# A change to a kernel

A Trainium2 kernel in raw Bass. Each change is traced through the code before it is run; then its result is given, and at the end why.

## The inputs

From the reference program:

~~~python
D_MODEL = 1024
BATCH = 1
SEQ = 256
DEPTH = 2
CHUNK = 64
Q_BLOCK = 128
NORM_EPS = 1e-6
MAX_STREAM_OFFSET = 4096
GDN_HEADS = 8
GDN_DK = 128
GDN_DV = 128
CONV_WIDTH = 4
GDN_QKV = 2 * GDN_HEADS * GDN_DK + GDN_HEADS * GDN_DV
GDN_Z = GDN_HEADS * GDN_DV
MLA_HEADS = 8
MLA_Q_LORA = 384
MLA_KV_LORA = 256
MLA_NOPE = 128
MLA_ROPE = 64
MLA_V = 128
MLA_QK_DIM = MLA_NOPE + MLA_ROPE
ROPE_BASE = 10000.0
D_FF = 4 * D_MODEL
N_BRANCHES = 2
PROJ_SIZES = (GDN_QKV, GDN_Z, GDN_HEADS, GDN_HEADS, MLA_Q_LORA, MLA_KV_LORA, MLA_ROPE, N_BRANCHES * D_MODEL)
PROJ_WIDTH = GDN_QKV + GDN_Z + 2 * GDN_HEADS + MLA_Q_LORA + MLA_KV_LORA + MLA_ROPE + N_BRANCHES * D_MODEL
kernel_name = "hybrid_gdn_mla_sandwich_trunk"
~~~

The reference program's inputs, by name, type and shape:

~~~text
x: float32 [1, 256, 1024]
positions: int32 [1, 256]
w_in: float32 [2, 1024, 6864]
conv_w: float32 [2, 4, 3072]
A_log: float32 [2, 8]
dt_bias: float32 [2, 8]
gdn_norm_w: float32 [2, 128]
q_a_norm_w: float32 [2, 384]
w_uq: float32 [2, 384, 1536]
kv_a_norm_w: float32 [2, 256]
w_ukv: float32 [2, 256, 2048]
w_branch_a: float32 [2, 1024, 1024]
w_branch_b: float32 [2, 1024, 1024]
w_out: float32 [2, 1024, 1024]
pre_mix_norm_w: float32 [2, 1024]
post_mix_norm_w: float32 [2, 1024]
pre_ffn_norm_w: float32 [2, 1024]
post_ffn_norm_w: float32 [2, 1024]
w_ff1: float32 [2, 1024, 4096]
w_ff2: float32 [2, 4096, 1024]
~~~

## The kernel

This version passes the check below. Parts that the changes do not touch are left out, as marked.

~~~python
from contextlib import ExitStack
import math
import numpy as np
import concourse.bass as bass
from concourse import mybir
F32 = mybir.dt.float32
F32R = mybir.dt.float32r
I32 = mybir.dt.int32
ALU = mybir.AluOpType
ACT = mybir.ActivationFunctionType
AX = mybir.AxisListType.X
P = 128
DEPTH, D, S = 2, 1024, 256
KD = D // P
NT = S // P
H, DK = 8, 128
ROPE, QL, KVL = 64, 384, 256
KQ, KKV = QL // P, KVL // P
EPS = 1e-6
CHUNK = 64
QKV = 3 * H * DK
# ... lines 22 to 25 left out
RING = 4
SIZES = [2 ** i for i in range(1, 7)]
PRE_MIX, POST_MIX, PRE_FFN, POST_FFN, CONV = 0, KD, 2 * KD, 3 * KD, 4 * KD
QA = CONV + 4 * (QKV // P)
KVA = QA + KQ
GDN = KVA + KKV
ALOG = GDN + 1
DTB = ALOG + H
NPRM = DTB + H
C_ID, C_UT, C_NEG, C_M1, C_LV, C_ONE, C_PERM, C_AM, C_FREQ = 0, 128, 256, 384, 512, 896, 1024, 1152, 1408
# ... lines 36 to 43 stand in the diff
            n += pieces
    return jobs, int(n)
JOBS, NPIECE = jobs_of_a_layer()
# ... lines 47 to 53 stand in the diff
def steps_through(n, job=False):
    if job:
        return sum(len(p) for _, _, p in JOBS[:n + 1])
# ... lines 57 to 59 left out
NSTEP = steps_through(NJOB - 1, job=True)
def evacs_through(j):
# ... lines 62 to 68 stand in the diff
        flush()
        if after:
            late.append((after, i))
    def flush():
        o.extend(late)
        late.clear()
    for i in range(4):
# ... lines 76 to 78 left out
        o.append(("conv", i))
        if i == 1:
# ... lines 81 to 123 stand in the diff
        if n < 4:
            job("z", n)
# ... lines 126 to 142 left out
    for i in range(4):
        job("yb", i, "hsplit")
# ... lines 145 to 161 stand in the diff
    with ExitStack() as ctx:
        base = [((nc.sbuf_base + 31) // 32) * 32]
# ... lines 164 to 173 left out
        xT = keep("xT", [P, KD, S])
# ... lines 175 to 177 left out
        cst = keep("cst", [P, NCST])
        prm_all = keep("prm_all", [P, DEPTH, NPRM])
        prm = keep("prm", [P, NPRM])
        cosT = keep("cosT", [P, S])
        sinT = keep("sinT", [P, S])
        sq = [keep(f"sq{i}", [P, 512]) for i in range(2)]
        rn = [keep(f"rn{i}", [P, 512]) for i in range(2)]
        ab_all = keep("ab_all", [P, DEPTH, KD * 16])
        ab_hi = keep("ab_hi", [P, KD * 16], F32R)
        ab_lo = keep("ab_lo", [P, KD * 16], F32R)
        sm = keep("sm", [P, 14, 32])
# ... lines 189 to 198 left out
        uh = ph("uh", [P, KD, S], 0, F32R)
# ... lines 200 to 205 left out
        DT = ph("DT", [P, 4, 4, P], 52)
        LT = ph("LT", [P, 4, 4, P], 60)
# ... lines 208 to 212 left out
        krx = ph("krx", [P, S], 81)
        kra = ph("kra", [P, S], 82)
        rl = ph("rl", [P, S], 83)
        latT = ph("latT", [P, 5, S], 84)
# ... lines 217 to 220 left out
        kn = ph("kn", [P, H, S], 111)
        kr = ph("kr", [P, S], 119)
        krz = ph("krz", [P, 2, S], 84)
        vt = ph("vt", [P, NT, H, DK], 120)
        utmp = ph("utmp", [P, KD, S], 99)
        usq = ph("usq", [P, KD, S], 107)
        abT = ph("abT", [16, S], 116)
        X = ph("X", [P, 4, 4, P], 52)
        PB = ph("PB", [P, 4, 4, 64], 32)
        qd = ph("qd", [P, H, P], 36)
# ... lines 231 to 247 left out
        fuh = ph("fuh", [P, KD, S], 0, F32R)
        ful = ph("ful", [P, KD, S], 8, F32R)
        yT = ph("yT", [P, KD, S], 120)
        futmp = ph("futmp", [P, KD, S], 16)
        fusq = ph("fusq", [P, KD, S], 24)
# ... lines 253 to 255 left out
        pos_i = ph("pos_i", [P, S], 0, I32)
        ang = ph("ang", [P, 4, S], 8)
        dense = [psum(f"dense{i}") for i in range(3)]
        side = [psum(f"side{i}") for i in range(5)]
# ... lines 260 to 263 left out
        ones = cst[:, C_ONE:C_ONE + P]
        perm = cst[:, C_PERM:C_PERM + P]
        amask = cst[:, C_AM:C_AM + S]
        def over_heads(ap, n):
            return ap.rearrange("p (a w) -> p a w", a=1).broadcast_to([P, n, ap.shape[1]])
        def along(ap, w):
            return ap.rearrange("p (n a) -> p n a", a=1).broadcast_to([P, ap.shape[1], w])
# ... lines 271 to 277 stand in the diff
        rises_per_layer = {}
        def signal(name, rises):
# ... lines 280 to 286 stand in the diff
        ab_split_lo, ab_mm, ab_z, ab_abs = (signal("ab_split_lo", 1), signal("ab_mm", 1), signal("ab_z", 2), signal("ab_abs", 1))
        ab_ex, ab_w, ab_ln, ab_rc = (signal("ab_ex", 1), signal("ab_w", 2), signal("ab_ln", 1), signal("ab_rc", 1))
        ab_sp, ab_a, ab_g, gc_mm = (signal("ab_sp", 3), signal("ab_a", 2), signal("ab_g", 1), signal("gc_mm", 1))
        gc_copied, gc_exp, conv_mid, silu_done = (signal("gc_copied", 3), signal("gc_exp", 2), signal("conv_mid", 72), signal("silu_done", 12))
# ... lines 291 to 297 stand in the diff
        x1_mask, x1_xt, x1_mm, x1_out = (signal("x1_mask", 4), signal("x1_xt", 4), signal("x1_mm", 4), signal("x1_out", 4))
        lv_p, lv_p_out, lv_v = (signal("lv_p", 24), signal("lv_p_out", 24), signal("lv_v", 24))
# ... lines 300 to 304 left out
        on_hi, on_lo, qr_mm, qr_b = (signal("on_hi", 4), signal("on_lo", 4), signal("qr_mm", 2), signal("qr_b", 4))
        qr_out, sc_mm, sm_mask, sm_max = (signal("qr_out", 2), signal("sc_mm", 6), signal("sm_mask", 6), signal("sm_max", 6))
# ... lines 307 to 313 stand in the diff
        def due(l, s, n):
            return l * rises_per_layer[s.name] + n
# ... lines 316 to 323 left out
        def piece_width(n):
            kind = next(k for k, _, p in JOBS if n in p)
            return KQ * 256 if kind == "uq" else PIECE
        def splits_wanted(j):
# ... lines 328 to 342 stand in the diff
                for s in range(RING):
                    sp.wait_ge(lo_ready, i * RING + s + 1)
                    sp.dma_start(raw[s][:], w_in[i * RING + s]).then_inc(loaded[s], 16)
            sp.wait_ge(x_by_pool, due(DEPTH, x_by_pool, 2))
            sp.wait_ge(x_by_dve, due(DEPTH, x_by_dve, 2))
            sp.dma_start(out, xT[:]).then_inc(s_out, 16)
            sp.wait_ge(s_out, 16)
        @block.tensor
        def _(pe):
            mm = nc.tensor.matmul
# ... lines 353 to 378 left out
            def job(l, j):
# ... lines 380 to 390 left out
                elif kind in ("ya", "yb", "out"):
                    a_, b_ = {"ya": (oh, ol), "yb": (ah, al), "out": (hh, hl)}[kind]
# ... lines 393 to 403 left out
                elif kind == "uq":
                    n = pieces[0]
                    piece(l, n)
                    if i == 0:
                        pe.wait_ge(lat_lo, due(l, lat_lo, 2))
                    r = chunk_products(bank, n, KKV, KQ, 256, lath, latl, True, True, KQ)
                    r.then_inc(steps_done, 1)
                elif kind == "kn":
                    n = pieces[0]
                    piece(l, n)
                    for c in range(2):
                        for k in range(KKV):
                            ws = slice(k * 512 + ((i % 2) * 2 + c) * P, k * 512 + ((i % 2) * 2 + c + 1) * P)
                            o_ = bank[:, c * S:(c + 1) * S]
                            mm(o_, whi[n % RING][:, ws], lath[:, k, :], start=(k == 0), stop=False)
# ... lines 419 to 421 left out
                elif kind == "vt":
# ... lines 423 to 425 left out
                    for k in range(KKV):
                        a_, b_ = lath[:, k, t * P:(t + 1) * P], latl[:, k, t * P:(t + 1) * P]
# ... lines 428 to 440 left out
                elif kind == "ff2":
                    for h_, n in enumerate(pieces):
                        piece(l, n)
                        if i == 0:
# ... lines 445 to 451 stand in the diff
                        pe.wait_ge(squared, due(l, squared, 4 * w + c // 2 + 1))
                    r = mm(side[0][:, 0:S], ones, q_[:, c, :], start=(c == 0), stop=(c == KD - 1))
                r.then_inc(sumsq, 1)
            def ab(l, _):
                pe.wait_ge(ab_split_lo, due(l, ab_split_lo, 1))
# ... lines 457 to 464 left out
            def logits(l, _):
# ... lines 466 to 498 left out
            def nrm(l, i):
# ... lines 500 to 505 left out
                mm(side[1 + 2 * (i % 2)][:], ones, sq[i % 2][:], start=True, stop=True).then_inc(nrm_mm, 1)
            def latn(l, i):
                if i == 0:
                    pe.wait_ge(vtrans_out, due(l, vtrans_out, 4))
                    pe.wait_ge(lat_sq, due(l, lat_sq, 1))
# ... lines 511 to 519 stand in the diff
                        r = mm(side[4][:, 0:S], ones, sq_q[:, e * S:(e + 1) * S], start=(e == 0), stop=(e == 2))
                    r.then_inc(lat_mm, 1)
            def ktrans(l, half):
                pe.wait_ge(nrm_out, due(l, nrm_out, 6 + 2 * half))
                if half == 0:
                    pe.wait_ge(dec_eg, due(l, dec_eg, 1))
# ... lines 526 to 528 left out
            def decay(l, g):
                b_ = 2 * (g % 2)
                if g == 0:
                    pe.wait_ge(nrm_out, due(l, nrm_out, 8))
                    pe.wait_ge(dec_eg, due(l, dec_eg, 2))
                elif g == 1:
                    pe.wait_ge(ktrans_out, due(l, ktrans_out, 2))
                else:
                    pe.wait_ge(dec_out, due(l, dec_out, 2 * (g - 1)))
                for e, h in enumerate(heads_of(g)):
                    cols = slice(e * P, (e + 1) * P)
                    ts_ = slice(g // 2 * P, (g // 2 + 1) * P)
                    mm(side[b_][:, cols], kT[:, h, ts_], kT[:, h, ts_], start=True, stop=True)
                    r = mm(side[b_ + 1][:, cols], kT[:, h, ts_], qT[:, h, ts_], start=True, stop=True)
                r.then_inc(dec_mm, 1)
# ... lines 544 to 638 left out
            def tr(l, n):
# ... lines 640 to 645 left out
            def pv(l, n):
# ... lines 647 to 650 left out
                for e, h in enumerate(hs):
                    o_ = side[3 + n % 2][:, e * P:(e + 1) * P]
                    for kt in range(qt + 1):
# ... lines 654 to 667 stand in the diff
                for what, n in ORDER:
                    if what in do:
                        do[what](l, n)
        @block.scalar
        def _(act):
            A = nc.scalar.activation
            def copy(o_, i_):
                return A(o_, i_, ACT.Copy)
            def split_hi(l, n):
                s = n % RING
                w = piece_width(n)
                act.wait_ge(loaded[s], (l * (NPIECE // RING) + n // RING + 1) * 16)
                act.wait_ge(steps_done, l * NSTEP + steps_through(n - RING) + RING)
                copy(whi[s][:, 0:w], raw[s][:, 0:w]).then_inc(hi_ready, 1)
            def rsqrt(l, rises, n, out_, in_, scale, bias_exp):
# ... lines 683 to 705 stand in the diff
                act.wait_ge(ab_abs, due(l, ab_abs, 1))
                A(sm[:, 2, :], sm[:, 1, :], ACT.Exp, scale=-1.0).then_inc(ab_ex, 1)
                act.wait_ge(ab_w, due(l, ab_w, 1))
                A(sm[:, 4, :], sm[:, 3, :], ACT.Ln).then_inc(ab_ln, 1)
                act.wait_ge(ab_sp, due(l, ab_sp, 3))
                A(sm[:, 8, :].rearrange("p (t n) -> p t n", t=NT)[:, :, 8:16],
                  sm[:, 7, :].rearrange("p (t n) -> p t n", t=NT)[:, :, 8:16], ACT.Exp, scale=-1.0).then_inc(ab_a, 1)
# ... lines 713 to 719 stand in the diff
                if kind in ("v", "q", "k"):
                    n = j
                    dst, chunk0 = conv_place(n)
                    for c in range(2):
                        x_ = A(dst[:, 2 * (n % 4) + c, :], bank[:, c * S:(c + 1) * S], ACT.Identity,
                               scale=prm[:, CONV + 3 * (QKV // P) + chunk0 + c:CONV + 3 * (QKV // P) + chunk0 + c + 1])
                    x_.then_inc(tap0, 1)
                    if n >= 2:
                        act.wait_ge(conv_mid, due(l, conv_mid, 6 * (n - 1)))
                    copy(cb[n % 2][:], bank[:]).then_inc(act_evac, 1)
# ... lines 730 to 740 stand in the diff
                elif kind == "kn":
                    copy(kn[:, pair, :], bank[:]).then_inc(act_evac, 1)
                elif kind == "vt":
                    h0 = 4 * (i // 2)
                    copy(vt[:, i % 2, h0:h0 + 4, :], bank[:]).then_inc(act_evac, 1)
                elif kind == "z":
                    if i == 0:
# ... lines 748 to 757 stand in the diff
                A(dst, dst, ACT.Silu).then_inc(silu_done, 1)
            def vtrans(l, i):
                t, half = i // 2, i % 2
                act.wait_ge(vtrans_mm, due(l, vtrans_mm, i + 1))
                copy(vtok[:, t, 4 * half:4 * half + 4, :], side[3 + i % 2][:]).then_inc(vtrans_out, 1)
            def lnexp(l, i):
                nc.scalar.preload_act_table_set("natural_log_exp_and_others")
                if i == 0:
# ... lines 766 to 792 stand in the diff
                copy(X[:, g], side[g][:]).then_inc(x1_out, 1)
            def lvT(l, i):
                act.wait_ge(lv_t, due(l, lv_t, i + 1))
                copy(XT[:, i % 4], side[i % 4][:]).then_inc(lv_t_out, 1)
            def t_st(l, half):
                act.wait_ge(t_stm, due(l, t_stm, half + 1))
                copy(st[:, 4 * half:4 * half + 4, :], side[2 + half][:]).then_inc(t_sto, 1)
            def t_o(l, half):
# ... lines 801 to 804 left out
            def onrm(l, i):
# ... lines 806 to 809 left out
            def osplit(l, i):
# ... lines 811 to 815 left out
            def tr(l, n):
# ... lines 817 to 820 left out
            def pv(l, n):
# ... lines 822 to 825 left out
            def sig(l, _):
                nc.scalar.preload_act_table(ACT.Sigmoid)
                act.wait_ge(dve_evac, l * NDVE_EVAC + evacs_through(FIRST["gate"] + 7)[1])
                flat = gates[:].rearrange("p b c s -> p (b c s)")
                for i in range(4):
                    part = flat[:, i * 1024:(i + 1) * 1024]
                    A(part, part, ACT.Sigmoid).then_inc(sig_done, 1)
                nc.scalar.preload_act_table_set("natural_log_exp_and_others")
            def hsplit(l, i):
                act.wait_ge(h_sum, due(l, h_sum, i + 1))
                copy(hh[:, 2 * i:2 * i + 2, :], hA[:, 2 * i:2 * i + 2, :]).then_inc(h_hi, 1)
            def post(l, w):
                act.wait_ge(y_mm, due(l, y_mm, 4 * w + 4))
                rsqrt(l, y_r, w, rn[0][:, 0:S], side[1][:, 0:S], 1.0 / D, 0.0)
# ... lines 840 to 853 stand in the diff
                    for p_ in pieces:
                        split_hi(l, p_)
# ... lines 856 to 858 left out
        def _(dve):
            V = nc.vector
            TT, TS, STT = V.tensor_tensor, V.tensor_scalar, V.scalar_tensor_tensor
            dve.sem_inc(lo_ready, RING)
            dve.sem_inc(x_by_dve, 2)
            def f32(ap):
                return ap.bitcast(F32)
            def split_lo(l, n):
                s = n % RING
                w = piece_width(n)
                dve.wait_ge(hi_ready, l * NPIECE + n + 1)
                TT(wlo[s][:, 0:w], raw[s][:, 0:w], f32(whi[s][:, 0:w]), ALU.subtract).then_inc(lo_ready, 1)
# ... lines 871 to 900 stand in the diff
            def logits(l, _):
                by_t = lambda n: sm[:, n, :].rearrange("p (t n) -> p t n", t=NT)
# ... lines 903 to 905 left out
                TT(by_t(0)[:, :, 0:8], raw_[:, :, 0:8], over_t(prm[:, DTB:DTB + H]), ALU.add).then_inc(ab_z, 1)
                TS(by_t(0)[:, :, 8:16], raw_[:, :, 8:16], -1.0, None, ALU.mult).then_inc(ab_z, 1)
# ... lines 908 to 930 left out
            def conv(l, n):
# ... lines 932 to 934 left out
                for back in range(1, 4):
                    for c in range(2):
                        m = 2 * (back - 1) + c
                        y_, x_ = dst[:, 2 * (n % 4) + c, back:], cb[n % 2][:, c, 0:S - back]
                        if back > 1:
                            dve.wait_ge(conv_mid, due(l, conv_mid, 6 * n + m - 1))
                        STT(y_, x_, col(CONV + (3 - back) * (QKV // P) + chunk0 + c), y_, ALU.mult,
                            ALU.add).then_inc(conv_mid, 1)
            def dt(l, g):
                dve.wait_ge(dt_mm, due(l, dt_mm, g + 1))
                dve.wait_ge(dt_fut, due(l, dt_fut, g + 1))
                TT(DT[:, g], heads4(side[g % 3][:]), DT[:, g], ALU.add).then_inc(dt_arg, 1)
            def nrm(l, i):
# ... lines 948 to 962 stand in the diff
                    dve.wait_ge(kr_mm, due(l, kr_mm, 1))
                    TT(kr[:], side[4][:, S:2 * S], sinT[:], ALU.mult).then_inc(kr_b, 1)
                    TT(kra[:], krx[:], cosT[:], ALU.mult).then_inc(kr_b, 1)
                    dve.wait_ge(kr_b, due(l, kr_b, 2))
                    TT(kr[:], kr[:], kra[:], ALU.add).then_inc(kr_b, 1)
                    dve.wait_ge(kr_b, due(l, kr_b, 3))
                    for e in range(2):
                        TS(krz[:, e, :], kr[:], cst[:, C_FREQ + 2 + e:C_FREQ + 3 + e], None, ALU.mult).then_inc(kr_out, 1)
            def qrope(l, i):
                q_ = qr[:, 2 * i:2 * i + 2, :]
# ... lines 973 to 988 left out
            def decay(l, g):
                b_ = 2 * (g % 2)
                dve.wait_ge(dec_mm, due(l, dec_mm, g + 1))
                dve.wait_ge(dec_exp, due(l, dec_exp, g + 1))
                for e, h in enumerate(heads_of(g)):
                    beta = sm[:, 8, 16 * (g // 2) + 8 + h:16 * (g // 2) + 9 + h]
                    x_ = STT(LT[:, g, e, :], side[b_][:, e * P:(e + 1) * P], beta, DT[:, g, e, :], ALU.mult, ALU.mult)
                x_.then_inc(dec_out, 1)
                TT(AT[:, g], heads4(side[b_ + 1][:]), DT[:, g], ALU.mult).then_inc(dec_out, 1)
# ... lines 998 to 1050 left out
            def pv(l, n):
# ... lines 1052 to 1057 left out
            def job(l, j):
                kind, i, _ = JOBS[j]
                bank = dense[j % 3]
                if kind in EVAC_BY_ACT:
                    return
                dve.wait_ge(steps_done, products_done(l, j))
                pair = slice(2 * (i % 4), 2 * (i % 4) + 2)
                b2 = bank[:].rearrange("p (c s) -> p c s", c=2)
                if kind == "gate":
                    V.tensor_copy(gates[:, i // 4, pair, :], b2).then_inc(dve_evac, 1)
# ... lines 1068 to 1073 stand in the diff
                    for c in range(2):
                        x_ = TS(yT[:, 2 * i + c, :], bank[:, c * S:(c + 1) * S], col((POST_FFN if w else POST_MIX) + 2 * i + c),
                                None, ALU.mult)
                    x_.then_inc(dve_evac, 1)
                elif kind == "yb":
                    TT(hB[i % 2][:].rearrange("p (c s) -> p c s", c=2), b2, gates[:, 1, pair, :],
                       ALU.mult).then_inc(dve_evac, 1)
                    dve.wait_ge(dve_evac, l * NDVE_EVAC + evacs_through(j)[1])
                    TT(hA[:, pair, :], hA[:, pair, :], hB[i % 2][:].rearrange("p (c s) -> p c s", c=2),
                       ALU.add).then_inc(h_sum, 1)
                elif kind == "ff1":
                    TS(fr[i % 4][:], bank[:], 0.0, None, ALU.max).then_inc(dve_evac, 1)
# ... lines 1086 to 1089 left out
            def post(l, w):
                dve.wait_ge(y_r, due(l, y_r, 2 * w + 2))
                dve.wait_ge(dve_evac, l * NDVE_EVAC + evacs_through(FIRST["ff2" if w else "out"] + 3)[1])
                def times_norm(c):
                    pair = slice(2 * c, 2 * c + 2)
                    TT(yT[:, pair, :], yT[:, pair, :], over_heads(rn[0][:, 0:S], 2), ALU.mult).then_inc(y_scaled, 1)
                for c in (0, 2):
# ... lines 1097 to 1099 left out
                    pair = slice(2 * c + 2, 2 * c + 4)
                    TT(xT[:, pair, :], xT[:, pair, :], yT[:, pair, :], ALU.add).then_inc(x_by_dve, 1)
            def fsplit(l, i):
# ... lines 1103 to 1114 stand in the diff
                ins.then_inc(s_trig, 1)
                dve.wait_ge(s_trig, n_[0])
# ... lines 1117 to 1124 left out
            for dst, shift, add in ((0, 0.25, 0.5 * math.pi), (1, 0.0, 0.0)):
# ... lines 1126 to 1130 left out
                step(STT(A_(dst), A_(3), -t3, A_(dst), ALU.mult, ALU.add))
                step(TS(A_(dst), A_(dst), add, None, ALU.add))
# ... lines 1133 to 1138 stand in the diff
                        split_lo(l, p_)
                    if what in do:
                        do[what](l, n)
        @block.gpsimd
        def _(pool):
            G = nc.gpsimd.tensor_tensor
            def nrm(l, i):
# ... lines 1146 to 1149 left out
                G(sq[i % 2][:], src, src, ALU.mult).then_inc(nrm_sq, 1)
            def dt(l, g):
# ... lines 1152 to 1164 stand in the diff
                pool.wait_ge(x1_mask, due(l, x1_mask, g + 1))
                G(XT[:, g], over_heads(ident, 4), XT[:, g], ALU.subtract).then_inc(x1_xt, 1)
            def onrm(l, i):
# ... lines 1168 to 1172 left out
            def osplit(l, i):
# ... lines 1174 to 1176 left out
                G(o_, o_, zs[:, 2 * i:2 * i + 2, :].rearrange("p c s -> p (c s)"), ALU.mult).then_inc(on_z, 1)
            def fsplit(l, i):
                pool.wait_ge(dve_evac, l * NDVE_EVAC + evacs_through(FIRST["ff1"] + i)[1])
                G(fr[i % 4][:], fr[i % 4][:], fr[i % 4][:], ALU.mult).then_inc(f_sq, 1)
            def post(l, w):
                for c in (0, 2):
# ... lines 1183 to 1190 stand in the diff
                    if what in do:
                        do[what](l, n)
# ... lines 1193 to 1199 left out
    for lv, s in enumerate(SIZES):
# ... lines 1201 to 1211 left out
def blocks(w, k0, kn_, cols):
    a = w[k0 * P:(k0 + kn_) * P][:, cols]
    return a.reshape(kn_, P, -1).transpose(1, 0, 2).reshape(P, -1)
def lay_out_weights(w_in, w_uq, w_ukv, w_a, w_b, w_out, w_ff1, w_ff2):
# ... lines 1216 to 1221 left out
    pieces = []
    for lyr in range(DEPTH):
        def wide(w, cols, kd=KD):
            for h_ in range(kd // 4):
                pieces.append(blocks(w, 4 * h_, 4, cols))
        for start in (v0, q0, k0):
            for i in range(4):
                wide(w_in[lyr], start + 256 * i + r(256))
        krope = kr0 + r(ROPE)
# ... lines 1231 to 1236 stand in the diff
                cols = np.concatenate([(2 * i + e) * per_head + r(DK) for e in range(2)])
            else:
# ... lines 1239 to 1248 stand in the diff
        for w in (w_a, w_b, w_out):
            for i in range(4):
# ... lines 1251 to 1256 left out
def lay_out_params(p):
    out = []
    for lyr in range(DEPTH):
        cols = [p[n][lyr].reshape(-1, P).T for n in ("pre_mix_norm_w", "post_mix_norm_w", "pre_ffn_norm_w", "post_ffn_norm_w")]
# ... lines 1261 to 1263 left out
        out.append(np.concatenate(cols, axis=1))
    return np.ascontiguousarray(np.stack(out, axis=1))
# ... lines 1266 to 1286 left out
~~~

## The check

Each version is built for the chip and then run in the instruction-level simulator with its race detector on. The run must end, and the outputs must be finite and agree with the reference within bounds. A version can fail by a data race, a semaphore race, a deadlock, NaN or inf, wrong values, a read of memory that it has not written, or a refusal by the build. The simulator fills memory that was never written with NaN and refuses most reads of bytes that still belong to an earlier tile.

## Change 1, to the kernel above

~~~diff
--- before.py
+++ after.py
@@ -36,8 +36,8 @@
 NCST = C_FREQ + 4
 def jobs_of_a_layer():
     jobs, n = [], 0
-    for kind, count, pieces in (("v", 4, 2), ("q", 4, 2), ("k", 4, 2), ("lat", 3, 2), ("uq", 6, 1), ("kn", 4, 0.5),
-                                ("vt", 4, 0.5), ("z", 4, 2), ("gate", 8, 2), ("ya", 4, 2), ("yb", 4, 2),
+    for kind, count, pieces in (("v", 4, 2), ("q", 4, 2), ("k", 4, 2), ("lat", 3, 2), ("kn", 4, 0.5), ("vt", 4, 0.5),
+                                ("uq", 6, 1), ("z", 4, 2), ("gate", 8, 2), ("ya", 4, 2), ("yb", 4, 2),
                                 ("out", 4, 2), ("ff1", 16, 2), ("ff2", 4, 8)):
         for i in range(count):
             jobs.append((kind, i, list(range(int(n), max(int(n) + 1, int(n + pieces))))))
@@ -47,7 +47,7 @@
 FIRST = {}
 for _j, (_k, _i, _p) in enumerate(JOBS):
     FIRST.setdefault(_k, _j)
-EVAC_BY_ACT = {"v", "q", "k", "lat", "uq", "kn", "vt", "z"}
+EVAC_BY_ACT = {"v", "q", "k", "uq", "kn", "vt", "z"}
 NJOB = len(JOBS)
 NACT_EVAC = sum(k in EVAC_BY_ACT for k, _, _ in JOBS)
 NDVE_EVAC = NJOB - NACT_EVAC
@@ -62,7 +62,7 @@
     mine = JOBS[j][0] in EVAC_BY_ACT
     return mine, sum((k in EVAC_BY_ACT) == mine for k, _, _ in JOBS[:j + 1])
 def schedule():
-    o = [("start", 0), ("pre", 0)]
+    o = [("start", 0), ("sq", 0), ("sq", 1), ("sq", 2), ("sq", 3), ("norm", 0)]
     late = []
     def job(kind, i, after=None):
         o.append(("job", FIRST[kind] + i))
@@ -81,43 +81,49 @@
             o += [("logits", 0), ("silu", 0)]
         if i:
             late.append(("silu", i))
-        if i == 2:
+        if i == 3:
             o.append(("gc", 0))
     for i in range(4):
         job("q", i)
         o.append(("conv", 4 + i))
         late.append(("silu", 4 + i))
-        o += [("vtrans", i), ("dt", i)]
+        if i:
+            o += [("vtrans", i - 1), ("dt", i - 1)]
     for i in range(4):
         job("k", i)
         o.append(("conv", 8 + i))
         late.append(("silu", 8 + i))
-    flush()
-    o.append(("lnexp", 0))
-    for i in range(8):
-        o.append(("nrm", i))
-        flush()
-        if i in (1, 3, 5):
-            job("lat", i // 2)
-            late.append(("latn", i // 2))
-    fill = [("uq", i) for i in range(6)] + [("kn", i) for i in range(4)] + [("vt", i) for i in range(4)]
-    o += [("ktrans", 0), ("ktrans", 1)]
+        if i == 0:
+            o += [("vtrans", 3), ("dt", 3)]
+    job("lat", 0)
+    o += [("lnexp", 0), ("nrm", 0), ("nrm", 1)]
+    job("lat", 1)
+    o += [("nrm", 2), ("latn", 0), ("nrm", 3)]
+    job("lat", 2)
+    o += [("nrm", 4), ("nrm", 5)]
+    job("kn", 0)
+    o += [("nrm", 6), ("nrm", 7)]
+    job("kn", 1)
+    o += [("latn", 1), ("ktrans", 0)]
+    job("kn", 2)
+    o.append(("ktrans", 1))
+    job("kn", 3)
     for g in range(4):
         o.append(("decay", g))
-        job(*fill.pop(0)) if g < 2 else None
+        job("vt", g)
     for g in range(4):
         o.append(("x1", g))
+        if g == 1:
+            job("uq", 0)
     for lv in range(len(SIZES)):
         for step in ("lvP", "lvV", "lvT"):
             for g in range(4):
                 o.append((step, lv * 4 + g))
-            if fill and step != "lvT":
-                kind, i = fill.pop(0)
-                job(kind, i)
-                if kind == "uq" and i >= 4:
-                    late.append(("qrope", i - 4))
+            if step == "lvP" and lv < 5:
+                job("uq", 1 + lv)
+                if lv >= 3:
+                    late.append(("qrope", lv - 3))
     flush()
-    assert not fill
     steps = ("t_v0", "t_st", "t_ks", "t_v1", "t_o")
     for n, step in enumerate(steps):
         o += [(step, 0), (step, 1)]
@@ -145,17 +151,17 @@
     flush()
     for i in range(4):
         job("out", i)
-        late.append(("ysum", i))
-    flush()
-    o += [("post", 0), ("pre", 1)]
+        if i in (1, 2):
+            o.append(("yadd", i - 1))
+    o += [("ysum", 0), ("post", 0), ("sq", 4), ("sq", 5), ("sq", 6), ("sq", 7), ("norm", 1)]
     for i in range(16):
         job("ff1", i, "fsplit")
     flush()
     for i in range(4):
         job("ff2", i)
-        late.append(("ysum", 4 + i))
-    flush()
-    o.append(("post", 1))
+        if i in (1, 2):
+            o.append(("yadd", 1 + i))
+    o += [("ysum", 1), ("post", 1)]
     return o
 ORDER = schedule()
 def build(nc, x_in, pos_in, w_in, ab_in, prm_in, cst_in, out):
@@ -271,7 +277,7 @@
         def S_(name):
             return ctx.enter_context(nc.semaphore(name))
         loaded = [S_(f"loaded{i}") for i in range(RING)]
-        s_in, s_out = S_("s_in"), S_("s_out")
+        s_tab, s_in, s_out = S_("s_tab"), S_("s_in"), S_("s_out")
         s_trig, s_trig_a = S_("s_trig"), S_("s_trig_a")
         hi_ready, lo_ready, steps_done = S_("hi_ready"), S_("lo_ready"), S_("steps_done")
         act_evac, dve_evac = S_("act_evac"), S_("dve_evac")
@@ -280,7 +286,7 @@
             s = S_(name)
             rises_per_layer[s.name] = rises
             return s
-        weighted, x_by_pool, x_by_dve = (signal("weighted", 2), signal("x_by_pool", 4), signal("x_by_dve", 4))
+        x_by_pool, x_by_dve, y_add = (signal("x_by_pool", 4), signal("x_by_dve", 4), signal("y_add", 4))
         prm_ready, squared, sumsq, rnorm = (signal("prm_ready", 1), signal("squared", 8), signal("sumsq", 2), signal("rnorm", 4))
         pre_scaled, u_hi, u_lo, ab_split_hi = (signal("pre_scaled", 8), signal("u_hi", 8), signal("u_lo", 8), signal("ab_split_hi", 1))
         ab_t, ab_t_copied = (signal("ab_t", 1), signal("ab_t_copied", 1))
@@ -291,7 +297,7 @@
         tap0, dt_fut, dt_mm, dt_arg = (signal("tap0", 12), signal("dt_fut", 4), signal("dt_mm", 4), signal("dt_arg", 4))
         vtrans_mm, vtrans_out, nrm_sq, nrm_mm = (signal("vtrans_mm", 4), signal("vtrans_out", 4), signal("nrm_sq", 8), signal("nrm_mm", 8))
         nrm_r, nrm_out, lat_sq, lat_mm = (signal("nrm_r", 16), signal("nrm_out", 8), signal("lat_sq", 3), signal("lat_mm", 2))
-        lat_r, lat_norm, lat_hi, lat_lo = (signal("lat_r", 4), signal("lat_norm", 5), signal("lat_hi", 2), signal("lat_lo", 2))
+        lat_r, lat_norm, lat_hi, lat_lo = (signal("lat_r", 4), signal("lat_norm", 2), signal("lat_hi", 2), signal("lat_lo", 2))
         kr_mm, kr_b, kr_out, ktrans_mm = (signal("kr_mm", 1), signal("kr_b", 3), signal("kr_out", 2), signal("ktrans_mm", 2))
         ktrans_out, dec_mm, dec_exp = (signal("ktrans_out", 2), signal("dec_mm", 4), signal("dec_exp", 4))
         dec_eg, dec_out, qd_out = (signal("dec_eg", 2), signal("dec_out", 8), signal("qd_out", 2))
@@ -307,7 +313,7 @@
         sm_sub, sm_exp, sm_sum, sm_rec = (signal("sm_sub", 6), signal("sm_exp", 6), signal("sm_sum", 6), signal("sm_rec", 6))
         sm_out, tr_mm, tr_out, pv_mm = (signal("sm_out", 6), signal("tr_mm", 6), signal("tr_out", 6), signal("pv_mm", 6))
         pv_hi, pv_lo, sig_done, h_sum = (signal("pv_hi", 6), signal("pv_lo", 6), signal("sig_done", 4), signal("h_sum", 4))
-        h_hi, h_lo, y_sq, y_mm = (signal("h_hi", 4), signal("h_lo", 4), signal("y_sq", 8), signal("y_mm", 8))
+        h_hi, h_lo, y_sq, y_mm = (signal("h_hi", 4), signal("h_lo", 4), signal("y_sq", 8), signal("y_mm", 2))
         y_r, y_scaled, f_sq = (signal("y_r", 4), signal("y_scaled", 8), signal("f_sq", 16))
         f_hi, f_lo = (signal("f_hi", 16), signal("f_lo", 16))
         block = ctx.enter_context(nc.Block())
@@ -328,15 +334,15 @@
             return min(JOBS[j][2][-1] + RING + (JOBS[j][0] not in ("uq", "kn", "vt")), NPIECE)
         splits_at, seen = [], 0
         for what, n in ORDER:
-            goal = RING if what == "start" else splits_wanted(n) if what == "job" else seen
+            goal = splits_wanted(n) if what == "job" else {("start", 0): 1, ("sq", 2): 2, ("norm", 0): 3}.get((what, n), seen)
             splits_at.append(range(seen, max(seen, goal)))
             seen = max(seen, goal)
         assert seen == NPIECE
         @block.sync
         def _(sp):
+            sp.dma_start(pos_i[:], pos_in).then_inc(s_tab, 16)
+            sp.dma_start(cst[:], cst_in).then_inc(s_tab, 16)
             sp.dma_start(xT[:], x_in).then_inc(s_in, 16)
-            sp.dma_start(pos_i[:], pos_in).then_inc(s_in, 16)
-            sp.dma_start(cst[:], cst_in).then_inc(s_in, 16)
             sp.dma_start(prm_all[:], prm_in).then_inc(s_in, 16)
             sp.dma_start(ab_all[:], ab_in).then_inc(s_in, 16)
             with sp.Fori(0, DEPTH * NPIECE // RING) as i:
@@ -445,7 +451,7 @@
                             pe.wait_ge(f_lo, due(l, f_lo, 2 * h_ + 2))
                         r = chunk_products(bank, n, 4 * h_, 4, 256, fh, fl, h_ == 0, h_ == 7, KF)
                         r.then_inc(steps_done, 1)
-            def pre(l, w):
+            def norm(l, w):
                 q_ = fusq if w else usq
                 for c in range(KD):
                     if c % 2 == 0:
@@ -511,9 +517,9 @@
                     for e in range(2):
                         r = mm(side[4][:, 0:S], ones, sq_kv[:, e * S:(e + 1) * S], start=(e == 0), stop=(e == 1))
                     r.then_inc(lat_mm, 1)
-                elif i == 2:
+                else:
                     pe.wait_ge(lat_r, due(l, lat_r, 1))
-                    pe.wait_ge(act_evac, l * NACT_EVAC + evacs_through(FIRST["lat"] + 2)[1])
+                    pe.wait_ge(dve_evac, l * NDVE_EVAC + evacs_through(FIRST["lat"] + 2)[1])
                     mm(side[4][:, S:2 * S], perm, krx[:], start=True, stop=True).then_inc(kr_mm, 1)
                     pe.wait_ge(lat_sq, due(l, lat_sq, 3))
                     for e in range(3):
@@ -654,14 +660,16 @@
                         p_ = PT[n % 2][:, (e * (qt + 1) + kt) * P:(e * (qt + 1) + kt + 1) * P]
                         r = mm(o_, vt[:, kt, h, :], p_, start=(kt == 0), stop=(kt == qt))
                 r.then_inc(pv_mm, 1)
-            def ysum(l, i):
-                w, c = divmod(i, 4)
-                pe.wait_ge(y_sq, due(l, y_sq, i + 1))
-                for e in range(2):
-                    r = mm(side[1][:, 0:S], ones, sq[i % 2][:, e * S:(e + 1) * S], start=(c == 0 and e == 0),
-                           stop=(c == 3 and e == 1))
+            def ysum(l, w):
+                pe.wait_ge(y_add, due(l, y_add, 2 * w + 2))
+                for n in range(2):
+                    if n:
+                        pe.wait_ge(y_sq, due(l, y_sq, 4 * w + 4))
+                    for e in range(2):
+                        r = mm(side[1][:, 0:S], ones, sq[n][:, e * S:(e + 1) * S], start=(n == 0 and e == 0),
+                               stop=(n == 1 and e == 1))
                 r.then_inc(y_mm, 1)
-            do = dict(pre=pre, ab=ab, logits=logits, dt=dt, job=job, gc=gc, vtrans=vtrans, nrm=nrm, latn=latn, ktrans=ktrans, decay=decay, x1=x1,
+            do = dict(norm=norm, ab=ab, logits=logits, dt=dt, job=job, gc=gc, vtrans=vtrans, nrm=nrm, latn=latn, ktrans=ktrans, decay=decay, x1=x1,
                       lvP=lvP, lvV=lvV, lvT=lvT, t_v0=t_v0, t_st=t_st, t_ks=t_ks, t_v1=t_v1, t_o=t_o, onrm=onrm,
                       sc=sc, tr=tr, pv=pv, ysum=ysum, qrope=qrope)
             with pe.Fori(0, DEPTH) as l:
@@ -683,23 +691,24 @@
                 A(out_, in_, ACT.Ln, scale=scale, bias=eps_col).then_inc(rises, 1)
                 act.wait_ge(rises, due(l, rises, 2 * n + 1))
                 A(out_, out_, ACT.Exp, scale=-0.5, bias=bias_exp).then_inc(rises, 1)
-            def start(l, _):
-                act.wait_ge(prm_ready, due(l, prm_ready, 1))
-                copy(ab_hi[:], ab_all[:, l, :]).then_inc(ab_split_hi, 1)
-                A(sm[:, 12, 0:H], prm[:, ALOG:ALOG + H], ACT.Exp).then_inc(ab_a, 1)
-            def pre(l, w):
-                t_, u_, q_ = (futmp, fuh, fusq) if w else (utmp, uh, usq)
-                for c in range(4):
-                    pair = slice(2 * c, 2 * c + 2)
-                    x_pair = x_by_dve if c % 2 else x_by_pool
-                    act.wait_ge(x_pair, due(l, x_pair, 1 + 2 * w + c // 2))
-                    A(q_[:, pair, :], xT[:, pair, :], ACT.Square).then_inc(squared, 1)
+            def sq_(l, n):
+                w, c = divmod(n, 4)
+                pair = slice(2 * c, 2 * c + 2)
+                x_pair = x_by_dve if c % 2 else x_by_pool
+                act.wait_ge(x_pair, due(l, x_pair, 1 + 2 * w + c // 2))
+                A((fusq if w else usq)[:, pair, :], xT[:, pair, :], ACT.Square).then_inc(squared, 1)
+            def norm(l, w):
+                t_, u_ = (futmp, fuh) if w else (utmp, uh)
                 act.wait_ge(sumsq, due(l, sumsq, w + 1))
                 rsqrt(l, rnorm, w, rn[1][:, 0:S], side[0][:, 0:S], 1.0 / D, 0.0)
                 for c in range(4):
                     pair = slice(2 * c, 2 * c + 2)
                     act.wait_ge(pre_scaled, due(l, pre_scaled, 4 * w + c + 1))
                     copy(u_[:, pair, :], t_[:, pair, :]).then_inc(u_hi, 1)
+                if w == 0:
+                    act.wait_ge(prm_ready, due(l, prm_ready, 1))
+                    copy(ab_hi[:], ab_all[:, l, :]).then_inc(ab_split_hi, 1)
+                    A(sm[:, 12, 0:H], prm[:, ALOG:ALOG + H], ACT.Exp).then_inc(ab_a, 1)
             def logits(l, _):
                 act.wait_ge(ab_z, due(l, ab_z, 2))
                 A(sm[:, 1, :], sm[:, 0, :], ACT.Abs).then_inc(ab_abs, 1)
@@ -713,7 +722,7 @@
             def job(l, j):
                 kind, i, _ = JOBS[j]
                 bank = dense[j % 3]
-                if kind not in EVAC_BY_ACT and kind not in ("out", "ff2"):
+                if kind not in EVAC_BY_ACT and kind not in ("lat", "out", "ff2"):
                     return
                 act.wait_ge(steps_done, products_done(l, j))
                 pair = slice(2 * i, 2 * i + 2)
@@ -730,11 +739,8 @@
                 elif kind == "lat":
                     if i < 2:
                         A(sq_kv[:] if i == 0 else sq_q[:, 0:512], bank[:], ACT.Square).then_inc(lat_sq, 1)
-                        copy(latT[:, pair, :], bank[:]).then_inc(act_evac, 1)
                     else:
                         A(sq_q[:, 512:768], bank[:, 0:S], ACT.Square).then_inc(lat_sq, 1)
-                        copy(latT[:, 4, :], bank[:, 0:S])
-                        copy(krx[:], bank[:, S:2 * S]).then_inc(act_evac, 1)
                 elif kind == "uq":
                     dst = qn[:, pair, :] if i < 4 else qr[:, 2 * (i - 4):2 * (i - 4) + 2, :]
                     copy(dst, bank[:]).then_inc(act_evac, 1)
@@ -748,10 +754,10 @@
                         act.wait_ge(qd_out, due(l, qd_out, 2))
                     A(zs[:, pair, :], bank[:], ACT.Silu).then_inc(act_evac, 1)
                 elif kind in ("out", "ff2"):
-                    n = i + (4 if kind == "ff2" else 0)
+                    w = kind == "ff2"
                     if i >= 2:
-                        act.wait_ge(y_mm, due(l, y_mm, n - 1))
-                    A(sq[i % 2][:], bank[:], ACT.Square).then_inc(y_sq, 1)
+                        act.wait_ge(y_add, due(l, y_add, 2 * w + i - 1))
+                    A(sq[min(i, 1)][:], bank[:], ACT.Square).then_inc(y_sq, 1)
             def silu(l, n):
                 dst = conv_place(n)[0][:, 2 * (n % 4):2 * (n % 4) + 2, :]
                 act.wait_ge(conv_mid, due(l, conv_mid, 6 * (n + 1)))
@@ -766,27 +772,25 @@
                     act.wait_ge(gc_copied, due(l, gc_copied, 3))
                     A(sm[:, 11, :], sm[:, 9, :], ACT.Exp).then_inc(gc_exp, 1)
                     A(sm[:, 13, :], sm[:, 10, :], ACT.Exp).then_inc(gc_exp, 1)
-                    act.wait_ge(vtrans_mm, due(l, vtrans_mm, 4))
-                    for g, bank in ((2, side[2]), (3, side[0])):
-                        act.wait_ge(dt_arg, due(l, dt_arg, g + 1))
-                        A(qd[:, 4 * (g - 2):4 * (g - 1), :], bank[:], ACT.Exp).then_inc(dec_eg, 1)
-                    for g in range(4):
-                        A(DT[:, g], DT[:, g], ACT.Exp).then_inc(dec_exp, 1)
             def nrm(l, i):
                 act.wait_ge(nrm_mm, due(l, nrm_mm, i + 1))
                 if i >= 2:
                     act.wait_ge(nrm_out, due(l, nrm_out, i - 1))
                 rsqrt(l, nrm_r, i, rn[i % 2][:], side[1 + 2 * (i % 2)][:], 1.0, lnscale_col if i < 4 else 0.0)
-            def latn(l, i):
-                if i == 1:
-                    return
-                n = 0 if i == 0 else 1
+                if i in (2, 3):
+                    act.wait_ge(vtrans_mm, due(l, vtrans_mm, 4))
+                    act.wait_ge(dt_arg, due(l, dt_arg, i + 1))
+                    A(qd[:, 4 * (i - 2):4 * (i - 1), :], side[2 if i == 2 else 0][:], ACT.Exp).then_inc(dec_eg, 1)
+            def decay(l, g):
+                act.wait_ge(dt_arg, due(l, dt_arg, g + 1))
+                A(DT[:, g], DT[:, g], ACT.Exp).then_inc(dec_exp, 1)
+            def latn(l, n):
                 act.wait_ge(lat_mm, due(l, lat_mm, n + 1))
                 if n:
-                    act.wait_ge(lat_norm, due(l, lat_norm, 2))
+                    act.wait_ge(lat_norm, due(l, lat_norm, 1))
                 rsqrt(l, lat_r, n, rl[:], side[4][:, 0:S], 1.0 / (QL if n else KVL), 0.0)
                 a_, b_ = (2, 5) if n else (0, 2)
-                act.wait_ge(lat_norm, due(l, lat_norm, 5 if n else 2))
+                act.wait_ge(lat_norm, due(l, lat_norm, n + 1))
                 copy(lath[:, a_:b_, :], latT[:, a_:b_, :]).then_inc(lat_hi, 1)
             def x1(l, g):
                 act.wait_ge(x1_mm, due(l, x1_mm, g + 1))
@@ -840,14 +844,14 @@
             def fsplit(l, i):
                 act.wait_ge(f_sq, due(l, f_sq, i + 1))
                 copy(fh[:, 2 * i:2 * i + 2, :], fr[i % 4][:]).then_inc(f_hi, 1)
-            do = dict(start=start, pre=pre, logits=logits, job=job, silu=silu, vtrans=vtrans, lnexp=lnexp, nrm=nrm, latn=latn,
-                      x1=x1, lvT=lvT, t_st=t_st, t_o=t_o, onrm=onrm, osplit=osplit, sc=sc, tr=tr, pv=pv, sig=sig,
+            do = dict(sq=sq_, norm=norm, logits=logits, job=job, silu=silu, vtrans=vtrans, lnexp=lnexp, nrm=nrm, latn=latn,
+                      decay=decay, x1=x1, lvT=lvT, t_st=t_st, t_o=t_o, onrm=onrm, osplit=osplit, sc=sc, tr=tr, pv=pv, sig=sig,
                       hsplit=hsplit, post=post, fsplit=fsplit)
-            act.wait_ge(s_in, 5 * 16)
             act.wait_ge(s_trig, 12)
             A(cosT[:], ang[:, 0, :], ACT.Sin).then_inc(s_trig_a, 1)
             act.wait_ge(s_trig, 20)
             A(sinT[:], ang[:, 1, :], ACT.Sin).then_inc(s_trig_a, 1)
+            act.wait_ge(s_in, 3 * 16)
             with act.Fori(0, DEPTH) as l:
                 nc.scalar.preload_act_table_set("natural_log_exp_and_others")
                 for (what, n), pieces in zip(ORDER, splits_at):
@@ -871,30 +875,28 @@
             def col(n):
                 return prm[:, n:n + 1]
             def start(l, _):
-                dve.wait_ge(x_by_pool, due(l, x_by_pool, 2))
                 V.tensor_copy(prm[:], prm_all[:, l, :]).then_inc(prm_ready, 1)
-                dve.wait_ge(ab_split_hi, due(l, ab_split_hi, 1))
-                TT(ab_lo[:], ab_all[:, l, :], f32(ab_hi[:]), ALU.subtract).then_inc(ab_split_lo, 1)
-            def pre(l, w):
+            def norm(l, w):
                 t_, uh_, ul_ = (futmp, fuh, ful) if w else (utmp, uh, ul)
                 dve.wait_ge(prm_ready, due(l, prm_ready, 1))
                 dve.wait_ge(x_by_pool, due(l, x_by_pool, 2 + 2 * w))
                 dve.wait_ge(x_by_dve, due(l, x_by_dve, 2 + 2 * w))
-                for c in range(KD):
-                    x_ = TS(t_[:, c, :], xT[:, c, :], col((PRE_FFN if w else PRE_MIX) + c), None, ALU.mult)
-                x_.then_inc(weighted, 1)
-                dve.wait_ge(weighted, due(l, weighted, w + 1))
                 dve.wait_ge(rnorm, due(l, rnorm, 2 * w + 2))
                 def low(c):
                     pair = slice(2 * c, 2 * c + 2)
                     dve.wait_ge(u_hi, due(l, u_hi, 4 * w + c + 1))
                     TT(ul_[:, pair, :], t_[:, pair, :], f32(uh_[:, pair, :]), ALU.subtract).then_inc(u_lo, 1)
                 for c in range(4):
-                    pair = slice(2 * c, 2 * c + 2)
-                    TT(t_[:, pair, :], t_[:, pair, :], over_heads(rn[1][:, 0:S], 2), ALU.mult).then_inc(pre_scaled, 1)
+                    for e in (2 * c, 2 * c + 1):
+                        x_ = STT(t_[:, e, :], xT[:, e, :], col((PRE_FFN if w else PRE_MIX) + e), rn[1][:, 0:S], ALU.mult,
+                                 ALU.mult)
+                    x_.then_inc(pre_scaled, 1)
                     if c >= 1:
                         low(c - 1)
                 low(3)
+                if w == 0:
+                    dve.wait_ge(ab_split_hi, due(l, ab_split_hi, 1))
+                    TT(ab_lo[:], ab_all[:, l, :], f32(ab_hi[:]), ALU.subtract).then_inc(ab_split_lo, 1)
             def ab(l, _):
                 dve.wait_ge(ab_t, due(l, ab_t, 1))
                 V.tensor_copy(abT[:], side[1][0:16, 0:S]).then_inc(ab_t_copied, 1)
@@ -948,15 +950,11 @@
                 dst = [qT, kT][i // 4][:, 2 * (i % 4):2 * (i % 4) + 2, :]
                 dve.wait_ge(nrm_r, due(l, nrm_r, 2 * i + 2))
                 TT(dst, dst, rn[i % 2][:].rearrange("p (c s) -> p c s", c=2), ALU.mult).then_inc(nrm_out, 1)
-            def latn(l, i):
-                if i == 1:
-                    return
-                n = 0 if i == 0 else 1
+            def latn(l, n):
                 a_, b_ = (2, 5) if n else (0, 2)
                 dve.wait_ge(lat_r, due(l, lat_r, 2 * n + 2))
-                for c in range(a_, b_):
-                    STT(latT[:, c, :], latT[:, c, :], col(QA + c - 2 if n else KVA + c), rl[:], ALU.mult,
-                        ALU.mult).then_inc(lat_norm, 1)
+                dve.wait_ge(dve_evac, l * NDVE_EVAC + evacs_through(FIRST["lat"] + 2 * n)[1])
+                TT(latT[:, a_:b_, :], latT[:, a_:b_, :], over_heads(rl[:], b_ - a_), ALU.mult).then_inc(lat_norm, 1)
                 dve.wait_ge(lat_hi, due(l, lat_hi, n + 1))
                 TT(latl[:, a_:b_, :], latT[:, a_:b_, :], f32(lath[:, a_:b_, :]), ALU.subtract).then_inc(lat_lo, 1)
                 if n:
@@ -1068,6 +1066,14 @@
                 elif kind == "ya":
                     dve.wait_ge(sig_done, due(l, sig_done, 4))
                     TT(hA[:, pair, :], b2, gates[:, 0, pair, :], ALU.mult).then_inc(dve_evac, 1)
+                elif kind == "lat":
+                    dve.wait_ge(lat_sq, due(l, lat_sq, i + 1))
+                    for c in range(2 if i < 2 else 1):
+                        x_ = TS(latT[:, 2 * i + c, :], bank[:, c * S:(c + 1) * S], col(KVA + c if i == 0 else QA + 2 * i - 2 + c),
+                                None, ALU.mult)
+                    if i == 2:
+                        x_ = V.tensor_copy(krx[:], bank[:, S:2 * S])
+                    x_.then_inc(dve_evac, 1)
                 elif kind in ("out", "ff2"):
                     w = kind == "ff2"
                     dve.wait_ge(y_sq, due(l, y_sq, 4 * w + i + 1))
@@ -1103,12 +1109,12 @@
                 dve.wait_ge(f_hi, due(l, f_hi, i + 1))
                 TT(fl[:, 2 * i:2 * i + 2, :], fr[i % 4][:].rearrange("p (c s) -> p c s", c=2),
                    f32(fh[:, 2 * i:2 * i + 2, :]), ALU.subtract).then_inc(f_lo, 1)
-            do = dict(start=start, pre=pre, ab=ab, logits=logits, gc=gc, dt=dt, conv=conv, nrm=nrm, latn=latn, qrope=qrope, ktrans=ktrans,
+            do = dict(start=start, norm=norm, ab=ab, logits=logits, gc=gc, dt=dt, conv=conv, nrm=nrm, latn=latn, qrope=qrope, ktrans=ktrans,
                       decay=decay, lvP=lvP, lvV=lvV, t_v0=t_v0, t_v1=t_v1, t_ks=t_ks, onrm=onrm, osplit=osplit, sc=sc, pv=pv, job=job,
                       hsplit=hsplit, post=post, fsplit=fsplit)
             V.memset(eps_col, EPS).then_inc(s_trig, 1)
             V.memset(lnscale_col, math.log(DK ** -0.5)).then_inc(s_trig, 1)
-            dve.wait_ge(s_in, 5 * 16)
+            dve.wait_ge(s_tab, 2 * 16)
             n_ = [2]
             def step(ins):
                 n_[0] += 1
@@ -1133,6 +1139,7 @@
                 step(TS(A_(dst), A_(dst), PI_BELOW, -PI_BELOW, ALU.min, ALU.max))
             dve.wait_ge(s_trig_a, 2)
             step(TS(sinT[:], sinT[:], cst[:, C_FREQ + 1:C_FREQ + 2], None, ALU.mult))
+            dve.wait_ge(s_in, 3 * 16)
             with dve.Fori(0, DEPTH) as l:
                 for (what, n), pieces in zip(ORDER, splits_at):
                     for p_ in pieces:
@@ -1152,13 +1159,18 @@
                 pool.wait_ge(gc_copied, due(l, gc_copied, 1))
                 gc_m = sm[:, 9, 16 * (g // 2) + 4 * (g % 2):16 * (g // 2) + 4 * (g % 2) + 4]
                 G(DT[:, g], over_heads(future, 4), along(gc_m, P), ALU.subtract).then_inc(dt_fut, 1)
-            def latn(l, i):
-                if i == 2:
+            def latn(l, n):
+                if n == 1:
                     for half in range(2):
                         hs = slice(4 * half, 4 * half + 4)
                         pool.wait_ge(dec_eg, due(l, dec_eg, half + 1))
                         pool.wait_ge(nrm_out, due(l, nrm_out, 4))
                         G(qd[:, hs, :], qT[:, hs, P:2 * P], qd[:, hs, :], ALU.mult).then_inc(qd_out, 1)
+            def yadd(l, n):
+                pool.wait_ge(y_sq, due(l, y_sq, 4 * (n // 2) + n % 2 + 2))
+                if n % 2:
+                    pool.wait_ge(y_add, due(l, y_add, n))
+                G(sq[0][:], sq[0][:], sq[1][:], ALU.add).then_inc(y_add, 1)
             def x1(l, g):
                 pool.wait_ge(dec_out, due(l, dec_out, 2 * g + 2))
                 G(XT[:, g], LT[:, g], over_heads(below1, 4), ALU.mult).then_inc(x1_mask, 1)
@@ -1183,8 +1195,9 @@
                     pair = slice(2 * c, 2 * c + 2)
                     pool.wait_ge(y_scaled, due(l, y_scaled, 4 * w + c + 1))
                     G(xT[:, pair, :], xT[:, pair, :], yT[:, pair, :], ALU.add).then_inc(x_by_pool, 1)
-            do = dict(nrm=nrm, dt=dt, latn=latn, x1=x1, onrm=onrm, osplit=osplit, fsplit=fsplit, post=post)
-            pool.wait_ge(s_in, 5 * 16)
+            do = dict(yadd=yadd, nrm=nrm, dt=dt, latn=latn, x1=x1, onrm=onrm, osplit=osplit, fsplit=fsplit, post=post)
+            pool.wait_ge(s_tab, 2 * 16)
+            pool.wait_ge(s_in, 3 * 16)
             pool.sem_inc(x_by_pool, 2)
             with pool.Fori(0, DEPTH) as l:
                 for what, n in ORDER:
@@ -1231,6 +1244,10 @@
         wide(w_in[lyr], ckv0 + r(256))
         wide(w_in[lyr], cq0 + r(256))
         wide(w_in[lyr], np.concatenate([cq0 + 256 + r(128), krope, krope]))
+        for part in range(2):
+            for half in range(2):
+                cols = np.concatenate([(4 * half + e) * 2 * DK + part * DK + r(DK) for e in range(4)])
+                pieces.append(blocks(w_ukv[lyr], 0, KKV, cols))
         per_head = DK + ROPE
         for i in range(6):
             if i < 4:
@@ -1239,10 +1256,6 @@
                 cols = np.concatenate([(4 * (i - 4) + e) * per_head + DK + r(ROPE) for e in range(4)])
             p_ = blocks(w_uq[lyr], 0, KQ, cols)
             pieces.append(np.pad(p_, ((0, 0), (0, PIECE - p_.shape[1]))))
-        for part in range(2):
-            for half in range(2):
-                cols = np.concatenate([(4 * half + e) * 2 * DK + part * DK + r(DK) for e in range(4)])
-                pieces.append(blocks(w_ukv[lyr], 0, KKV, cols))
         for start, count in ((z0, 4), (g0, 8)):
             for i in range(count):
                 wide(w_in[lyr], start + 256 * i + r(256))
~~~

### Trace

1. Hunks in diff order.
- Job table: `kn` and `vt` now precede `uq`. `lat` leaves `EVAC_BY_ACT`, so its evacuations count on `dve_evac`.
- `schedule`: `pre` becomes `sq` and `norm`. `gc`, `vtrans`, `dt`, `nrm`, `lat`, `latn`, `kn`, `vt` and `uq` move. `ysum` now runs once per half, and `yadd` is new.
- Semaphores: `s_tab` and `y_add` (4) are new, `weighted` is gone, `lat_norm` goes from 5 to 2, and `y_mm` from 8 to 2.
- Splits: goals for `start`, `sq 2` and `norm 0`. SP: `pos_i` and `cst` load first, on `s_tab`.
- PE: `norm` is renamed, `latn` has two cases, and `ysum` works per half with `sq[0]`, `sq[1]` and `side[1]`.
- ACT: `sq_`, `norm`, `decay`, `latn`, the `lat` squares, the `out`/`ff2` squares, and the `qd` exponentials inside `nrm`.
- DVE: `norm` by STT, `latn` by one TT, a `lat` evacuation into `latT` and `krx`, and new start waits.
- Pool: `latn` and `yadd`, and new start waits.
- Weight layout: the `w_ukv` pieces come before the `w_uq` pieces.

2. Piece numbers. `v`, `q` and `k` take pieces 0 to 23 and `lat` takes 24 to 29. `kn` takes 30, 30, 31, 31, `vt` takes 32, 32, 33, 33, and `uq` takes 34 to 39. The host appends four `w_ukv` blocks (two parts by two halves) and then six `w_uq` blocks, so the layouts agree.

3. Splits. Goals grow 1, 2, 3, then the first job `v 0` (pieces 0, 1) asks for 1+4+1 = 6. `lat 0` asks for 30 and `lat 1` for 32. ACT and DVE walk the same `splits_at`, and piece 30 is split before job `lat 1`, ahead of `kn 0`. The order is consistent.

4. Start-up waits. `s_tab` counts two DMAs, 32, and DVE waits for `2 * 16`. `s_in` counts `xT`, `prm_all` and `ab_all`, 48, and every waiter asks for `3 * 16`. Each wait is for the full total, so no partial count from another DMA can satisfy it. ACT's Sin reads `ang` after `s_trig` 12, which DVE raises only after its `s_tab` wait.

5. DVE `norm`. Does the STT read `rn[1]` too early? It follows `rnorm` at `2 * w + 2`, after the Exp, and `x_by_pool` and `x_by_dve` at 2 + 2w cover `xT`. Each `pre_scaled` rise is on the second STT of a pair, and DVE is a FIFO queue. STT with a column scalar and two SBUF tensors is a form already used here. `ab_hi` is copied before `ab_split_hi` rises, and `ab_lo` follows that wait.

6. `lat` evacuation. DVE waits for `lat_sq` i+1 before reading the bank, so ACT's square and DVE's read do not share it in time. `krx` is written by the last op of job `lat 2`, which carries the increment. PE's `kr_mm` waits for that `dve_evac`. DVE `latn` waits for evacuation `lat 0` or `lat 2`, and `lat_norm` is raised once per n, matching ACT's `n + 1`.

7. `qd` and `DT`. ACT `nrm 2` reads `side[2]` after `dt_arg` 3 and `nrm 3` reads `side[0]` after `dt_arg` 4. `dt 3` is ordered after `k 0`, well before `nrm 2`, so there is no cycle. PE `decay 0` waits for `dec_eg` 2 before writing `side[0]`. DVE `decay` waits for `dec_exp` g+1, raised by ACT `decay`.

8. `kn` before `uq`. Who orders the first read of `lath`? Only `uq 0` shows `pe.wait_ge(lat_lo, due(l, lat_lo, 2))`. Formerly that stood ahead of `kn`. Now `kn 0` runs `piece(l, n)` and then `mm(o_, whi[n % RING][:, ws], lath[:, k, :], ...)`.
`lath[:, 0:2]` comes from ACT `latn 0` (`lat_hi`), and `latl` from DVE (`lat_lo`). Piece 30's readiness predates `latn 0`, and bank 0's earlier user is job 12, `lat 0`, whose evacuation also predates it. PE `nrm 5` may order part of this through `nrm_r`, but its waits are in left-out lines, as is the head of `job`. No printed wait covers the read, so a race is likely but partly dependent on unseen lines.

9. `yadd` counts. w=0: squares 0 and 1 fill `sq[0]` and `sq[1]`, and `yadd 0` waits for `y_sq` 2. ACT i=2 waits for `y_add` 1 and rewrites `sq[1]`. `yadd 1` waits for `y_sq` 3 and `y_add` 1. ACT i=3 waits for `y_add` 2. w=1: `yadd 2` waits for 6, `yadd 3` for 7 and `y_add` 3, and ACT for 3 and 4. The sums are right, and Pool touches SBUF only.

10. PE `ysum`. It waits for `y_add` 2w+2, issues the `sq[0]` pair, waits for `y_sq` 4w+4, issues the `sq[1]` pair, and then performs `r.then_inc(y_mm, 1)` once. The increment is outside the loops. Thus `y_mm` is 1 after `ysum 0` of layer 0 and 2 after `ysum 1`, which matches `signal("y_mm", 2)`.

11. Who waits on `y_mm`? The old ACT wait in `out`/`ff2` was replaced by `y_add`. ACT `post` remains: `act.wait_ge(y_mm, due(l, y_mm, 4 * w + 4))`. It is printed outside the diff's hunks, so it is unchanged.
At l=0, w=0 it asks for 0*2 + 4 = 4, while the value is 1. The next increment is from `ysum 1`, which needs `y_add` 4 and hence ACT's squares of `ff2`. These stand after `post 0` on the ACT queue, which is in order.
DVE `post 0` waits for `y_r` 2, raised only by ACT's `rsqrt` after the stuck wait. `x_by_dve` and `x_by_pool` then stay short, and nothing else raises `y_mm`. All engines stop. Even the whole of layer 0 could supply only 2.

12. Weighing. The `y_mm` wait of 4 against an attainable 1 blocks ACT in the first layer on every schedule and rests on printed lines alone. The `kn` read of `lath` and `latl` comes earlier in program order and would appear as a data race if the left-out waits do not cover it. It ranks second because it depends on unseen lines. The expected result is a hang at `post 0` of layer 0.

Verdict before the run: it deadlocks (chance of passing: 2 in 100).

### Result

The version failed with a data race.

~~~text
RaceCondition: Single-core race (core 0)
READ(latl_99) without proper synchronization with prior op WRITE(latl_99) which is DVE instruction #165, but this READ is only synchronized with DVE instructions through #164.
Prior Instruction I-7630 : DVE TensorTensor wait:S[lat_hi]>=R[DVE_tmp_7209] out=[dt.float32r@latl_99_set:[[1280, 128], [1, 512]]] in=[dt.float32@latT_97_set:[[1280, 128], [1, 512]], dt.float32@lath_98_set:[[1280, 128], [1, 512]]] op=AluOpType.subtract  update:S[lat_lo]++1
Current Instruction I-1232 :  PE Matmult out=[dt.float32@dense0_set:[[512, 128], [1, 256]]] in=[dt.float32r@latl_99_set:[[1280, 128], [1, 256]], dt.float32r@whi2_56_set:[[1024, 128], [1, 128]]] start_tensor_calc=False stop_tensor_calc=False tile_size=(128, 128) tile_position=(0, 0) 
~~~

## Trying a fix

Step 8 found it: PE's `kn 0` (I-1232, `whi2`, `dense0`) reads `latl` before DVE #165 (I-7630, `lat_lo`) is covered; ordering reaches #164. `kn 0` must wait for `lat_lo` 1. Step 11's stale `y_mm` target, likewise left behind, must become w + 1.

~~~diff
--- before.py
+++ after.py
@@ -418,4 +418,6 @@
                     n = pieces[0]
                     piece(l, n)
+                    if i == 0:
+                        pe.wait_ge(lat_lo, due(l, lat_lo, 1))
                     for c in range(2):
                         for k in range(KKV):
@@ -840,5 +842,5 @@
                 copy(hh[:, 2 * i:2 * i + 2, :], hA[:, 2 * i:2 * i + 2, :]).then_inc(h_hi, 1)
             def post(l, w):
-                act.wait_ge(y_mm, due(l, y_mm, 4 * w + 4))
+                act.wait_ge(y_mm, due(l, y_mm, w + 1))
                 rsqrt(l, y_r, w, rn[0][:, 0:S], side[1][:, 0:S], 1.0 / D, 0.0)
             def fsplit(l, i):
~~~

`lat_lo` 1 follows `lat_hi` 1, so the wait covers `lath` and `latl` for `kn` and `vt`. Every engine has `latn 0` before `kn 0`, so no cycle arises. `y_mm` 1 and 2 match the two `ysum` calls. The remaining risk lies in the moved steps: `kn` is written earlier over shared addresses, and bank waits in left-out lines may not fit the new order. The printed counts agree, so passing is more likely than not. Chance of passing: 80 in 100.

The patched version passed the check.

The run confirms that the new wait and the changed count satisfy the simulator's checks (the patched version was not run on a chip). The hang on `y_mm` was not seen alone, and no run tested either hunk by itself. The patch cures both faults and keeps the new job order. In return, the `lath` products of `kn 0` now wait for the low part too, so their overlap with the subtract is given up. The printed lines show no other place to mend.

## Why change 1 failed

The rule comes from the message and from the Trainium skill's architecture page: engines run independently and only a semaphore orders them. Before the change, the stronger `lat_lo` 2 wait of `uq 0` protected `kn` by PE's program order.

A wait for a count that the signal cannot reach blocks its queue, which was the second fault, by the code.

On a chip, PE could read stale low parts whenever DVE lags. That is real harm, though dependent on timing (not run).

The trace in hindsight. Step 12 went wrong, building on step 8. Step 8 found the exact read and missing wait, then called the race "partly dependent on unseen lines". Step 12 ranked it second for that reason, below a hang that comes much later in the order.

The printed code allowed more. `lat_lo` is the only signal attached to the subtract, so indirect cover would need a later DVE signal that reaches PE before `kn 0`. Step 8 proposed only `nrm_r`, with waits that it could not see. It said that this path may order "part of this", but did not separate `lath`, written after ACT's wait on `lat_norm`, from `latl`, which DVE writes only after ACT has copied `lath`.

Steps 10 and 11 hold as a second fault by the code: `y_mm` reaches 1 while ACT asks for 4. The hang itself was not run, because the race was reported first.

To carry over. When jobs are reordered, find which job carried the wait for each shared operand, and give the new first reader a wait on the signal of that operand's last writer, unless another chain of waits already orders that write before the read. An indirect path through another engine covers, of the first engine's writes, only those that came before the signal that the other engine received.
